# A change to a kernel

A Trainium2 kernel in Tile. Each change is traced through the code before it is run; then its result is given, and at the end why.

## The inputs

From the reference program:

~~~python
D_MODEL = 2048
BATCH = 1
SEQ = 256
DEPTH = 2
N_MIXERS = 2
N_CONF = (DEPTH + 1) // 2
N_MAMBA = DEPTH // 2
CONF_KERNEL = 31
D_FF = 4 * D_MODEL
MB_EXPAND = 2
D_INNER = MB_EXPAND * D_MODEL
MB_HEADDIM = 64
MB_HEADS = D_INNER // MB_HEADDIM
MB_GROUPS = 8
MB_HPG = MB_HEADS // MB_GROUPS
MB_STATE = 128
MB_CONV = 4
MB_CHUNK = 128
MB_CONV_CH = D_INNER + 2 * MB_GROUPS * MB_STATE
MB_IN_COLS = 2 * D_INNER + 2 * MB_GROUPS * MB_STATE + MB_HEADS
EPS = 1e-6
kernel_name = "hybrid_conformer_conv_mamba2_ssd_adaln"
_drawn_inputs = setup_inputs
def setup_inputs(seed: int = 0) -> dict:
    key = jax.random.key(seed)
    ks = jax.random.split(key, 32)
    f32 = jnp.float32
    def nrm(k, shape, scale):
        return jax.random.normal(k, shape, f32) * scale
    dt0 = jnp.exp(jax.random.uniform(ks[20], (N_MAMBA, MB_HEADS), f32, np.log(1e-3), np.log(1e-1)))
    dt_bias = dt0 + jnp.log(-jnp.expm1(-dt0))
    a_log = jnp.log(jax.random.uniform(ks[21], (N_MAMBA, MB_HEADS), f32, 1.0, 16.0))
    return {
        "x": nrm(ks[0], (BATCH, SEQ, D_MODEL), 1.0),
        "c": nrm(ks[1], (BATCH, D_MODEL), 1.0),
        "w_mod": nrm(ks[2], (DEPTH, D_MODEL, 6 * D_MODEL), 0.5 * D_MODEL ** -0.5),
        "b_mod": nrm(ks[3], (DEPTH, 6 * D_MODEL), 0.02),
        "norm_mix_g": 1.0 + nrm(ks[4], (DEPTH, D_MODEL), 0.02),
        "norm_mlp_g": 1.0 + nrm(ks[5], (DEPTH, D_MODEL), 0.02),
        "final_norm_g": 1.0 + nrm(ks[6], (D_MODEL,), 0.02),
        "cf_w_pw1": nrm(ks[7], (N_CONF, D_MODEL, 2 * D_MODEL), D_MODEL ** -0.5),
        "cf_b_pw1": nrm(ks[8], (N_CONF, 2 * D_MODEL), 0.02),
        "cf_w_dw": nrm(ks[9], (N_CONF, CONF_KERNEL, D_MODEL), CONF_KERNEL ** -0.5),
        "cf_b_dw": nrm(ks[10], (N_CONF, D_MODEL), 0.02),
        "cf_ln_g": 1.0 + nrm(ks[11], (N_CONF, D_MODEL), 0.02),
        "cf_ln_b": nrm(ks[12], (N_CONF, D_MODEL), 0.02),
        "cf_w_pw2": nrm(ks[13], (N_CONF, D_MODEL, D_MODEL), D_MODEL ** -0.5),
        "cf_b_pw2": nrm(ks[14], (N_CONF, D_MODEL), 0.02),
        "mb_w_in": nrm(ks[15], (N_MAMBA, D_MODEL, MB_IN_COLS), D_MODEL ** -0.5),
        "mb_conv_w": nrm(ks[16], (N_MAMBA, MB_CONV, MB_CONV_CH), MB_CONV ** -0.5),
        "mb_conv_b": nrm(ks[17], (N_MAMBA, MB_CONV_CH), 0.02),
        "mb_dt_bias": dt_bias,
        "mb_a_log": a_log,
        "mb_d": 1.0 + nrm(ks[18], (N_MAMBA, MB_HEADS), 0.02),
        "mb_norm_g": 1.0 + nrm(ks[19], (N_MAMBA, D_INNER), 0.02),
        "mb_w_out": nrm(ks[22], (N_MAMBA, D_INNER, D_MODEL), D_INNER ** -0.5),
        "mlp_w1": nrm(ks[23], (DEPTH, D_MODEL, D_FF), D_MODEL ** -0.5),
        "mlp_w2": nrm(ks[24], (DEPTH, D_FF, D_MODEL), D_FF ** -0.5),
    }
def setup_inputs(seed=0):
    import zlib
    import numpy as np
    out = dict(_drawn_inputs(seed))
    spreads = {}
    factors = {'norm_mix_g': 6.126,
     'norm_mlp_g': 4.384,
     'final_norm_g': 7.93,
     'cf_b_pw1': 8.0,
     'cf_b_dw': 6.936,
     'cf_ln_g': 8.0,
     'cf_ln_b': 8.0,
     'cf_b_pw2': 8.0,
     'mb_conv_b': 54.687,
     'mb_d': 64.0,
     'mb_norm_g': 64.0}
    for name, (base, spread) in spreads.items():
        noise = np.random.default_rng([zlib.crc32(name.encode()), seed]).standard_normal(out[name].shape)
        drawn = base * np.exp(spread * noise) if base else spread * noise
        out[name] = __import__('jax').numpy.asarray(drawn.astype(out[name].dtype))
    for name, factor in factors.items():
        out[name] = (out[name] * factor).astype(out[name].dtype)
    return out
~~~

## The kernel

This version passes the check below. Parts that the changes do not touch are left out, as marked.

~~~python
import numpy as np
from contextlib import ExitStack
import concourse.bass as bass
import concourse.tile as tile
from concourse import mybir
from concourse.masks import make_identity
F32 = mybir.dt.float32
F32R = mybir.dt.float32r
AF = mybir.ActivationFunctionType
ALU = mybir.AluOpType
PSUM = bass.MemoryType.PSUM
DRAM = bass.MemoryType.DRAM
P = 128
T = 256
D = 2048
NT = D // P
FF = 8192
TAPS = 31
HEADS = 64
GROUPS = 8
Q = 128
EPS = 1e-6
NEG = -1.0e30
SH1, SC1, G1, SH2, SC2, G2 = range(6)
def spread(n, slots):
    return [(i + 1) * n // slots - i * n // slots for i in range(slots)]
AHEAD, AHEAD_IN, AHEAD_OUT = 150, 200, 300
AHEAD_EMPTY = 60
AHEAD_GLU, AHEAD_CHAIN, AHEAD_NORM = 40, 400, 200
LATER = (G1, SC2, SH2, G2)
RATE_PW1 = spread(8, 20)
BETWEEN = 4, 6
RATE_PW2 = [2, 1, 1, 1] + spread(13, 12)
RATE_OPEN = spread(12, 12)
RATE_MLP = spread(80, 116) + [0] * 50
RATE_OUT = spread(24, 32)
FIRST = 3
OPEN = 3
ACT_TAPS = 24
DIAG, PE_TAPS, FEW_TAPS = 3, 15, 12
EARLY = [(0, G1, g) for g in range(4)] + [(0, s, g) for g in range(4) for s in (SC2, SH2)]
PE_GROUPS = {(0, G1, g) for g in range(4)} | {(0, SC2, 0)}
_FIELDS = [
    ("c", 16), ("b_mod", 192), ("norm_mix_g", 32), ("norm_mlp_g", 32), ("final_g", 16),
    ("b_pw1", 32), ("w_dw", 16 * TAPS), ("b_dw", 16), ("ln_g", 16), ("ln_b", 16), ("b_pw2", 16),
    ("conv_w", 48 * 4), ("conv_b", 48), ("d_skip", 32), ("norm_g", 32), ("dt_bias", 1), ("a_log", 1),
]
OFF = {}
# ... lines 49 to 52 left out
NPAR = _o
def _cols(v):
    return np.asarray(v).reshape(-1, P).T
def _tiles(w, cols=512, kt=4):
    k, n = w.shape
    return np.ascontiguousarray(
        w.reshape(k // (kt * P), kt, P, n // cols, cols).transpose(3, 0, 2, 1, 4))
# ... lines 60 to 83 left out
    wm = a["w_mod"].reshape(2, D, 6, NT, P)
# ... lines 85 to 88 left out
    diag = np.zeros((DIAG, P, PE_TAPS, P), f)
# ... lines 90 to 106 left out
OUT_SHAPE = (2, P, D)
def unlayout(o):
    return np.ascontiguousarray(o.reshape(1, T, D))
def lag(n):
    for _ in range(n):
        yield
class Trunk:
    def __init__(self, ctx, nc, tc, a):
        self.nc, self.tc, self.a = nc, tc, a
        pool = lambda n, **kw: ctx.enter_context(tc.tile_pool(name=n, **kw))
        self.one = pool("one", bufs=1)
        self.big = pool("big", bufs=1)
        self.wp = pool("wp", bufs=1)
        self.tp = pool("tp", bufs=2)
        self.mm = pool("mm", bufs=6, space=PSUM)
        self.ms = pool("ms", bufs=2, space=PSUM)
        self.dr = pool("dr", bufs=1, space=DRAM)
        self.uid = 0
        self.jobs = []
        self.todo = []
        self.ahead = AHEAD
        self.ring, self.rings = 0, ("wm", "hid", "hid")
        self.mod = {}
        self.rows_left = []
        self.prologue()
    def nm(self, s):
        self.uid += 1
        return f"{s}_{self.uid}"
    def t(self, tag, shape, dt=F32, bufs=None):
        kw = {} if bufs is None else {"bufs": bufs}
        return self.tp.tile(shape, dt, tag=tag, name=self.nm(tag), **kw)
    def b(self, tag, shape, dt=F32, bufs=4):
        return self.big.tile(shape, dt, tag=tag, name=self.nm(tag), bufs=bufs)
    def bank(self, pool, tag):
        return pool.tile([P, 512], F32, tag=tag, name=self.nm(tag))
    def col(self, field, i, n=1):
        o = OFF[field] + i
        return self.par[:, o:o + n]
    def const(self, name, shape):
        return self.one.tile(shape, F32, tag=name, name=name)
    def prologue(self):
        nc, a = self.nc, self.a
        self.h = [self.b("h", [P, 4, T]) for _ in range(4)]
        self.par = self.const("par", [P, NPAR])
        scb = self.const("scb", [P, D])
        self.scb = scb
        self.ones = self.const("ones", [P, P])
        nc.gpsimd.memset(self.ones, 1.0)
        nc.sync.dma_start(out=scb, in_=a["crow"].broadcast_to([P, D]))
        nc.scalar.dma_start(out=self.par, in_=a["par"])
        for g in range(4):
            nc.sync.dma_start(out=self.h[g], in_=a["xT"][g])
        for i in range(2):
            v = scb[:, i * 1024:(i + 1) * 1024]
            nc.scalar.activation(out=v, in_=v, func=AF.Silu)
        self.scol = self.const("scol", [P, NT])
        nc.scalar.activation(out=self.scol, in_=self.col("c", 0, NT), func=AF.Silu)
        self.ident = self.const("ident", [P, P])
        make_identity(nc, self.ident)
        self.mask = self.const("mask", [P, Q])
        nc.gpsimd.memset(self.mask, 0.0)
        nc.gpsimd.affine_select(out=self.mask, in_=self.mask, pattern=[[1, Q]],
                                compare_op=ALU.is_ge, fill=NEG, base=0, channel_multiplier=-1)
        self.eps = self.const("eps", [P, 1])
        nc.gpsimd.memset(self.eps, EPS)
        self.sel = self.t("bT", [P, T], bufs=1)[:, :P]
        nc.gpsimd.memset(self.sel, 0.0)
        for t in range(4):
            nc.gpsimd.memset(self.sel[32 * t:32 * t + 1, :], 1.0)
    def mod_tile(self, layer, seg, kg):
        key = (layer, seg, kg)
        if key not in self.mod:
            self.mod[key] = self.one.tile([P, 4], F32, tag=f"mod{layer}{seg}{kg}",
                                          name=f"mod{layer}{seg}{kg}")
        return self.mod[key]
    def gemv(self, layer, seg, ct, halves=False):
        nc = self.nc
        self.ring += 1
        tag = self.rings[self.ring % len(self.rings)]
        w = self.b(tag, [P, D], bufs=4 if tag == "hid" else 2)
        self.stream(w, self.a["wmT"][layer, seg, ct])
        g, i = divmod(ct, 4)
        m = self.mod_tile(layer, seg, g)
        if (layer, seg, g) in PE_GROUPS:
            if i == 0:
                self.row_sums = self.bank(self.mm, "mm")
            for t in range(4):
                kt = 4 * i + t
                self.pe = nc.tensor.matmul(
                    self.row_sums[32 * t:32 * t + 32, :], lhsT=self.scol[:, kt:kt + 1].broadcast_to([P, 32]),
                    rhs=w[:, t * 512:(t + 1) * 512], start=i == 0, stop=i == 3, skip_group_check=True).ins
            if i == 3:
                row = self.t("t2", [P, 512], bufs=3)
                nc.scalar.copy(out=row, in_=self.row_sums)
                self.rows_left.append((row, m, layer, seg, g))
                if len(self.rows_left) > 1:
                    self.columns()
            return
        nc.vector.scalar_tensor_tensor(out=w, in0=w, scalar=1.0, in1=self.scb, op0=ALU.mult,
                                       op1=ALU.mult, accum_out=m[:, i:i + 1])
        if halves and i == 1:
            self.mod_done(layer, seg, g, 0, 2)
        elif i == 3:
            self.mod_done(layer, seg, g, 2 if halves else 0, 4)
    def columns(self):
        nc = self.nc
        row, m, layer, seg, g = self.rows_left.pop(0)
        ps = self.bank(self.mm, "mm")
        with self.tc.issue_after(self.pe):
            for j in range(4):
                nc.tensor.matmul(ps[:, j:j + 1], lhsT=row[:, j * P:(j + 1) * P], rhs=self.sel[:, :1],
                                 start=j == 0, stop=True, skip_group_check=True)
        nc.scalar.copy(out=m, in_=ps[:, :4])
        self.mod_done(layer, seg, g)
    def mod_done(self, layer, seg, kg, i0=0, i1=4):
        nc = self.nc
        m = self.mod_tile(layer, seg, kg)[:, i0:i1]
        n = i1 - i0
        nc.gpsimd.tensor_tensor(out=m, in0=m, in1=self.col("b_mod", (layer * 6 + seg) * NT + 4 * kg + i0, n),
                                op=ALU.add)
        if seg in (SC1, SC2):
            g = "norm_mix_g" if seg == SC1 else "norm_mlp_g"
            nc.gpsimd.tensor_scalar(out=m, in0=m, scalar1=1.0, scalar2=1.0, op0=ALU.add, op1=ALU.mult)
            nc.gpsimd.tensor_tensor(out=m, in0=m, in1=self.col(g, layer * NT + 4 * kg + i0, n), op=ALU.mult)
    def queue_mod(self, layer, *segs):
        self.jobs += [(layer, s, ct) for s in segs for ct in range(NT)]
    def pump(self, n):
        for _ in range(n):
            if self.jobs:
                self.gemv(*self.jobs.pop(0))
    def need(self, layer, *segs, kg=3):
        while any(j[0] == layer and j[1] in segs and j[2] < 4 * kg + 4 for j in self.jobs):
            self.pump(1)
    def stream(self, dst, src):
        self.tc.keep_in_program_order(self.nc.sync.dma_start(out=dst, in_=src))
    def load_w(self, src):
        w = self.wp.tile([P, 4, 512], F32, tag="w32", name=self.nm("w32"), bufs=3)
        self.stream(w, src)
        return w
    def split_w(self, w):
        nc = self.nc
        out = []
        for i in range(2):
            s = slice(2 * i, 2 * i + 2)
            wh = self.wp.tile([P, 2, 512], F32R, tag="wh", name=self.nm("wh"), bufs=3)
            wl = self.wp.tile([P, 2, 512], F32R, tag="wl", name=self.nm("wl"), bufs=3)
            nc.scalar.copy(out=wh, in_=w[:, s, :])
            nc.vector.tensor_tensor(out=wl, in0=w[:, s, :], in1=wh.bitcast(F32), op=ALU.subtract)
            out.append((wh, wl))
        return out
    def products(self, bank, w, x, k, t, cs, single, start, stop):
        def mm(out, lhsT, rhs, **kw):
            self.pe = self.nc.tensor.matmul(out, lhsT=lhsT, rhs=rhs, skip_group_check=True, **kw).ins
        wh, wl = w
        if single:
            mm(bank, wh[:, k, cs], x[:, t, :T], start=start, stop=False)
            mm(bank, wh[:, k, cs], x[:, t, T:], start=False, stop=False)
            mm(bank, wl[:, k, cs], x[:, t, :T], start=False, stop=stop)
        else:
            mm(bank, wh[:, k, cs], x[:, t, :], start=start, stop=False)
            mm(bank[:, T:], wl[:, k, cs], x[:, t, :T], start=False, stop=stop)
    def block(self, src, rhs, evac, pump=None, single=False, ahead=None):
        banks = [self.bank(self.mm, "mm") for _ in range(4)]
        if single:
            banks = [v[:, :T] for v in banks]
        for g in range(4):
            w = self.load_w(src[g])
            if pump:
                self.pump(pump(g))
            with self.tc.high_priority(self.ahead if ahead is None else ahead):
                parts = self.split_w(w)
            for i, hl in enumerate(parts):
                for j in range(4):
                    cs = slice(j * P, (j + 1) * P)
                    for k in range(2):
                        t = 2 * i + k
                        self.products(banks[j], hl, rhs[g], k, t, cs, single, g == 0 and t == 0, g == 3 and t == 3)
                    if g == 3 and i == 1:
                        evac(j, [banks[j]] if single else [banks[j][:, T:], banks[j][:, :T]])
                    if j % 2:
                        self.step()
    def block_t(self, src, rhs, evac):
        banks = [self.bank(self.mm, "mm") for _ in range(2)]
        mm = self.nc.tensor.matmul
# ... lines 291 to 315 left out
    def outer(self, srcs, make, evac, pump):
        banks = [[self.bank(self.mm, "mm") for _ in range(2)] for _ in srcs]
        for g in range(4):
            x = make(g)
            for b, src in enumerate(srcs):
                w = self.load_w(src[g])
                with self.tc.issue_after(self.split):
                    self.pump(pump(g))
                with self.tc.high_priority(self.ahead if g or b else 0):
                    parts = self.split_w(w)
                for i, hl in enumerate(parts):
                    for j in (0, 2, 1, 3):
                        o = banks[b][j % 2][:, (j // 2) * T:(j // 2 + 1) * T]
                        for k in range(2):
                            t = 2 * i + k
                            self.products(o, hl, x, k, t, slice(j * P, (j + 1) * P), True,
                                          g == 0 and t == 0 and j < 2, g == 3 and t == 3)
                        if g == 3 and i == 1 and j >= 2:
                            for q in (j - 2, j):
                                evac(b, q, [banks[b][j - 2][:, (q // 2) * T:(q // 2 + 1) * T]])
    def total(self, parts):
        if len(parts) == 1:
            return parts[0]
        s = self.t("lo", [P, T], bufs=2)
        self.nc.scalar.copy(out=s, in_=parts[0])
        self.nc.vector.tensor_add(s, parts[1], s)
        return s
    def split_x(self, dst, t, src, bias=None):
        nc = self.nc
        hi, lo = dst[:, t, :T], dst[:, t, T:]
        if bias is None:
            nc.scalar.copy(out=hi, in_=src)
            ins = nc.vector.tensor_tensor(out=lo, in0=src, in1=hi.bitcast(F32), op=ALU.subtract)
        else:
            nc.scalar.activation(out=hi, in_=src, func=AF.Identity, bias=bias)
            ins = nc.vector.scalar_tensor_tensor(out=lo, in0=src, scalar=bias, in1=hi.bitcast(F32),
                                                 op0=ALU.add, op1=ALU.subtract)
        return ins.ins
    def rstd_bcast(self, sums, n):
        nc = self.nc
        ps = self.bank(self.ms, "ms")[:, :T]
        for i, s in enumerate(sums):
            nc.tensor.matmul(ps, lhsT=self.ones, rhs=s, start=i == 0, stop=i == len(sums) - 1)
        r = self.t("t2", [P, T], bufs=3)
        nc.scalar.activation(out=r, in_=ps, func=AF.Sqrt, scale=1.0 / n, bias=self.eps)
        nc.vector.reciprocal(r, r)
        return r
    def rstd_cols(self, sums, n):
        nc = self.nc
        ps = self.bank(self.ms, "ms")
        for i, s in enumerate(sums):
            for q in range(2):
                nc.tensor.matmul(ps[:, q:q + 1], lhsT=s[:, q * P:(q + 1) * P], rhs=self.ones[:, :1],
                                 start=i == 0 and q == 0, stop=i == len(sums) - 1, skip_group_check=True)
        r = self.t("rcol", [P, 2])
        nc.scalar.activation(out=r, in_=ps[:, :2], func=AF.Sqrt, scale=1.0 / n, bias=self.eps)
        nc.vector.reciprocal(r, r)
        return r
    def spread(self, r):
        nc = self.nc
        dg = self.t("diag", [P, 2, P], bufs=1)
        ps = self.bank(self.ms, "ms")
        for q in range(2):
            nc.vector.tensor_scalar_mul(out=dg[:, q, :], in0=self.ident, scalar1=r[:, q:q + 1])
            nc.tensor.matmul(ps[:, q * P:(q + 1) * P], lhsT=self.ones, rhs=dg[:, q, :], start=True, stop=True)
        return ps[:, :T]
    def square_sum(self, sums, src, fold=True):
        nc = self.nc
        if len(sums) == 2 and fold:
            nc.vector.tensor_add(sums[0], sums[0], sums[1])
            sums = sums[:1]
        sq = self.t("sq" if sums else "ssum", [P, T], bufs=4 if sums else 1)
        nc.scalar.activation(out=sq, in_=src, func=AF.Square)
        return sums + [sq]
    def modulate(self, r, layer, sc, sh, g):
        ug = self.b("u", [P, 4, 2 * T], F32R)
        for t in range(4):
            m = self.t("nrm", [P, T], bufs=2)
            self.nc.vector.scalar_tensor_tensor(
                out=m, in0=self.h[g][:, t, :], scalar=self.mod_tile(layer, sc, g)[:, t:t + 1],
                in1=r, op0=ALU.mult, op1=ALU.mult)
            self.split = self.split_x(ug, t, m, self.mod_tile(layer, sh, g)[:, t:t + 1])
        return ug
    def conformer(self):
        nc, a = self.nc, self.a
        ss = []
        for g in range(4):
            sq = self.b("acc", [P, 4, T], bufs=5)
            for t in range(4):
                nc.scalar.activation(out=sq[:, t, :], in_=self.h[g][:, t, :], func=AF.Square)
                ss.append(sq[:, t, :])
        r = self.rstd_bcast(ss, D)
        room = [self.b("u", [P, 8 * T]) for _ in range(4)]
        u = [v[:, :4 * T].rearrange("p (k t) -> p k t", k=4) for v in room]
        W = T + TAPS - 1
# ... lines 411 to 413 left out
        dd = [self.b("acc", [P, 4, T], bufs=5) for _ in range(4)]
        st = {"m0": None, "sq": [], "sums": None}
        def vectors(g, t0, t1):
            for t in range(t0, t1):
                m = self.t("nrm", [P, T], bufs=2)
                nc.vector.scalar_tensor_tensor(
                    out=m, in0=self.h[g][:, t, :], scalar=self.mod_tile(0, SC1, g)[:, t:t + 1],
                    in1=r, op0=ALU.mult, op1=ALU.mult)
                nc.scalar.activation(out=u[g][:, t, :], in_=m, func=AF.Identity,
                                     bias=self.mod_tile(0, SH1, g)[:, t:t + 1])
        def glu(ct, bank):
            with self.tc.high_priority(AHEAD_GLU):
                sg = self.t("a", [P, T], bufs=3)
# ... lines 427 to 430 left out
        def conv(ct):
            vp = vpad[ct % 12]
            few = ct >= NT - DIAG
            k0, k1 = (PE_TAPS, PE_TAPS + FEW_TAPS) if few else (0, ACT_TAPS)
            def products(p4, k):
                for q in range(4):
                    nc.scalar.activation(out=p4[:, q, :], in_=vp[:, k + q:k + q + T], func=AF.Identity,
                                         scale=self.col("w_dw", ct * TAPS + k + q),
                                         bias=self.col("b_dw", ct) if k + q == k0 else 0.0)
                return p4
            four = lambda tag: self.wp.tile([P, 4, T], F32, tag=tag, name=self.nm("taps"), bufs=3)
            if few:
                i = ct - (NT - DIAG)
                part = (self.bank(self.mm, "mm") if i else self.bank(self.ms, "ms"))[:, :T]
                with self.tc.issue_after(self.pe):
                    for k in range(PE_TAPS):
                        nc.tensor.matmul(part, lhsT=diag[i][:, k, :], rhs=vp[:, k:k + T], start=k == 0,
                                         stop=k == PE_TAPS - 1)
            wide = products(four("wh"), k0)
            for k in range(k0 + 4, k1, 4):
                nc.vector.tensor_add(wide, wide, products(four("wl"), k))
            for k in range(k1, TAPS):
                o = wide[:, k % 4, :]
                nc.vector.scalar_tensor_tensor(out=o, in0=vp[:, k:k + T], scalar=self.col("w_dw", ct * TAPS + k),
                                               in1=o, op0=ALU.mult, op1=ALU.add)
            if few:
                nc.vector.tensor_add(wide[:, 0, :], part, wide[:, 0, :])
            nc.vector.tensor_add(wide[:, :2, :], wide[:, :2, :], wide[:, 2:, :])
            y = wide[:, 0, :]
            nc.vector.tensor_add(y, y, wide[:, 1, :])
            return y
        def close(ct, y):
            d = dd[ct // 4][:, ct % 4, :]
            if ct == 0:
                ps = self.bank(self.ms, "ms")
                with self.tc.issue_after(self.pe):
                    nc.tensor.matmul(ps[:, :T], lhsT=self.ones, rhs=y, start=True, stop=True)
                st["m0"] = self.t("ssum", [P, T], bufs=1)
                nc.scalar.mul(out=st["m0"], in_=ps[:, :T], mul=1.0 / P)
            nc.vector.tensor_sub(d, y, st["m0"])
            tag = (("sq", 4), ("lo", 2), ("nrm", 2))[0 if ct // 4 % 2 == 0 else 1 + ct % 2]
            sq = self.t(tag[0], [P, T], bufs=tag[1])
            nc.scalar.activation(out=sq, in_=d, func=AF.Square)
            st["sq"].append((d, sq))
        def moments(g):
            if g == 0:
                st["sums"] = self.bank(self.ms, "ms")
            with self.tc.issue_after(self.pe):
                for e in range(2):
                    for j in range(4):
                        nc.tensor.matmul(st["sums"][32 * j:32 * j + 32, e * T:(e + 1) * T], lhsT=self.ones[:, :32],
                                         rhs=st["sq"][4 * g + j][e], start=g == 0 and e == 0, stop=g == 2,
                                         skip_group_check=True)
        def native(blocks, done, pump=None, hook=None):
            banks = [[self.bank(self.mm, "mm") for _ in range(2)] for _ in blocks]
            ws = [None] * len(blocks)
            def load(i, g):
                ws[i] = self.load_w(a["pw1"][blocks[i], g])
            def products(i, g, t0, t1):
                b, w = blocks[i], ws[i]
                order = [(j, t) for t in range(t0, t1) for j in range(4)] if g == 0 else [
                    (j, t) for j in (0, 2, 1, 3) for t in range(t0, t1)]
                for j, t in order:
                    o = banks[i][j % 2][:, (j // 2) * T:(j // 2 + 1) * T]
                    self.pe = nc.tensor.matmul(o, lhsT=w[:, t, j * P:(j + 1) * P], rhs=u[g][:, t, :],
                                               start=g == 0 and t == 0 and j < 2, stop=g == 3 and t == 3,
                                               skip_group_check=True).ins
                    if g == 3 and t == 3 and j >= 2:
                        done(2 * b + j - 2, banks[i][j - 2])
            if len(blocks) == 1:
                for g in range(4):
                    if hook and g == 2:
                        hook()
                    load(0, g)
                    self.pump(pump(g))
                    products(0, g, 0, 4)
                return
            vec = lambda n: [self.gemv(0, s, 4 * n[0] + n[1], halves=n[0] == 3) for s in (SC1, SH1)]
            for t in range(4):
                vec((0, t))
            vectors(0, 0, 4)
            for g in range(3):
                for i in range(3):
                    load(i, g)
                    products(i, g, 0, 4)
                    if i < 2:
                        vec((g + 1, i))
                if g < 2:
                    for t in (2, 3):
                        vec((g + 1, t))
                    vectors(g + 1, 0, 4)
            vectors(3, 0, 2)
            for i in range(3):
                if i:
                    vec((3, 1 + i))
                load(i, 3)
                products(i, 3, 0, 2)
            vectors(3, 2, 4)
            for i in range(3):
                products(i, 3, 2, 4)
        native(list(range(FIRST)), glu)
        self.jobs += [(l, s, 4 * g + i) for l, s, g in EARLY for i in range(4)]
        rate = iter(RATE_PW1)
        pump = lambda g: next(rate)
        y = conv(0)
        native([FIRST], glu, pump=pump, hook=lambda: close(0, y))
        ct = 1
        for b in range(FIRST + 1, 8):
            for _ in range(3):
                close(ct, conv(ct))
                ct += 1
            if b >= 6:
                moments(b - 6)
            if b == 7:
                self.rings = ("wm",)
                diag = []
                for i in range(DIAG):
                    diag.append(self.b("hid", [P, PE_TAPS, P]))
                    self.stream(diag[i], a["diag"][i])
            native([b], glu, pump=pump)
        with self.tc.issue_after(st["gate"]):
            nc.scalar.activation(out=self.t("rcol", [P, 2])[:, :1], in_=self.eps, func=AF.Sqrt)
        self.pump(BETWEEN[0])
        close(ct, conv(ct))
        ct += 1
        moments(2)
        rows = self.t("t2", [P, 2 * T], bufs=3)
        nc.scalar.copy(out=rows, in_=st["sums"])
        ps = self.bank(self.mm, "mm")
        with self.tc.issue_after(self.pe):
            nc.tensor.matmul(ps, lhsT=self.sel, rhs=rows, start=True, stop=False, skip_group_check=True)
        while ct < NT:
            close(ct, conv(ct))
            ct += 1
        with self.tc.high_priority(AHEAD_CHAIN):
            for i in range(12, NT):
                for e in range(2):
                    self.pe = nc.tensor.matmul(ps[:, e * T:(e + 1) * T], lhsT=self.ones, rhs=st["sq"][i][e], start=False,
                                               stop=i == NT - 1, skip_group_check=True).ins
            mean, var, msq = (self.t("a", [P, T], bufs=3) for _ in range(3))
            nc.vector.tensor_scalar_mul(out=mean, in0=ps[:, :T], scalar1=1.0 / D)
# ... lines 572 to 579 left out
        for g in range(4):
            with self.tc.high_priority(AHEAD_CHAIN if g == 0 else AHEAD_NORM):
# ... lines 582 to 585 left out
                for t in range(4):
                    ct, d = 4 * g + t, dd[g][:, t, :]
                    if not g:
                        nc.vector.tensor_sub(d, d, mean)
                        nc.vector.tensor_mul(d, d, var)
                    nc.scalar.activation(out=d, in_=d, func=AF.Silu, scale=self.col("ln_g", ct),
                                         bias=self.col("ln_b", ct))
                    last = self.split_x(vg, t, d)
                v.append(vg)
        self.rings = ("wm", "hid", "hid")
        with self.tc.issue_after(self.pe):
            self.pump(BETWEEN[1])
        rate = iter(RATE_PW2)
        def pump(g):
            n = next(rate)
            if g == 2:
                while self.rows_left:
                    self.columns()
            with self.tc.issue_after(last):
                self.pump(n)
            return 0
        st = {"ss": []}
        gate = lambda b: self.mod_tile(0, G1, b)
        for b in range(4):
            self.need(0, G1, kg=b)
            gb = self.t("gb", [P, 4], bufs=2)
            nc.gpsimd.tensor_tensor(out=gb, in0=gate(b), in1=self.col("b_pw2", 4 * b, 4), op=ALU.mult)
            for j in range(4):
                hj = self.h[b][:, j, :]
                nc.scalar.activation(out=hj, in_=hj, func=AF.Identity, bias=gb[:, j:j + 1])
            self.block(a["pw2"][b], v, self.into_h(st, b, gate), pump=pump, single=True)
        return st["ss"]
    def into_h(self, st, b, gate, after=None):
        nc = self.nc
        g = lambda j: gate(b)[:, j:j + 1]
        h = lambda j: self.h[b][:, j, :]
        if "acc" in st:
            for j in range(4):
                nc.vector.scalar_tensor_tensor(out=h(j), in0=st["acc"][b][:, j, :], scalar=g(j), in1=h(j),
                                               op0=ALU.mult, op1=ALU.add)
        def evac(j, parts):
            for v in parts:
                nc.vector.scalar_tensor_tensor(out=h(j), in0=v, scalar=g(j), in1=h(j), op0=ALU.mult, op1=ALU.add)
            st["ss"] = self.square_sum(st["ss"], h(j), fold=b < 3 or j < 2)
            if after:
                after(4 * b + j, h(j))
        return evac
    def into_acc(self, st, b, first):
        nc = self.nc
        def evac(j, parts):
            if first and j == 0:
                st["acc"][b] = self.b("acc", [P, 4, T], bufs=5)
            o = st["acc"][b][:, j, :]
            for i, v in enumerate(parts):
                if first and i == 0:
                    nc.scalar.copy(out=o, in_=v)
                else:
                    nc.vector.tensor_add(o, v, o)
        return evac
    def mlp(self, layer, ss, pump=None, after=None, first=None):
        nc, a = self.nc, self.a
        r = self.rstd_bcast(ss, D)
        u = []
        st = {"acc": [None] * 4, "ss": []}
        gate = lambda b: self.mod_tile(layer, G2, b)
        self.sq_row = self.t("mom", [P, 2, 4], bufs=1)
        def make(g):
            self.need(layer, SC2, SH2, kg=g)
            u.append(self.modulate(r, layer, SC2, SH2, g))
            return u[g]
        for c in range(4):
            hid = [None] * 4
            def act(b, j, parts):
                if hid[b] is None:
                    self.rings = ("wm",)
                    hid[b] = self.b("hid", [P, 4, 2 * T], F32R)
                s = self.total(parts)
                q = self.t("a", [P, T], bufs=3)
# ... lines 664 to 715 left out
    def into_rows(self, b, last):
        nc = self.nc
        def evac(q, bank):
            h = self.ht[q][:, b * 512:(b + 1) * 512]
            v = self.t("t2", [P, 512], bufs=3)
            nc.vector.tensor_mul(v, bank, self.gate_row[b])
            if not last:
                nc.gpsimd.tensor_tensor(out=h, in0=h, in1=v, op=ALU.add)
                return
            nc.vector.tensor_add(h, h, v)
            nc.scalar.activation(out=v, in_=h, func=AF.Square, accum_out=self.sq_row[:, q, b:b + 1])
            nc.vector.tensor_mul(h, h, self.fg_row[b])
        return evac
    def mamba(self, ss):
        nc, a = self.nc, self.a
        self.need(1, SC1, SH1)
        r = self.rstd_bcast(ss, D)
        u = [self.modulate(r, 1, SC1, SH1, g) for g in range(4)]
        self.time_steps(u)
        self.xpad = [self.one.tile([P, 3 + T], F32, tag=f"xpad{i}", name=f"xpad{i}") for i in range(5)]
        for v in self.xpad:
            nc.gpsimd.memset(v[:, :3], 0.0)
        self.nxp = 0
        self.out_hl = [None] * 8
        self.late = [None] * 8
        state, conv = {}, []
        def item(i, parts):
            g, k = divmod(i, 10)
            cur = state.setdefault(g, {})
# ... lines 745 to 782 left out
        self.ahead = AHEAD_IN
# ... lines 784 to 787 left out
        self.ahead = AHEAD_OUT
        st = {"acc": [None] * 4, "ss": []}
        gate = lambda b: self.mod_tile(1, G1, b)
        rate = iter(RATE_OUT)
        pump = lambda g: next(rate)
# ... lines 793 to 800 left out
        self.ahead = AHEAD
        return st["ss"]
    def time_steps(self, u):
        nc, a = self.nc, self.a
        H = HEADS
        w = self.wp.tile([P, NT, P], F32, tag="w32", name=self.nm("w32"), bufs=3)
        self.stream(w, a["wdt"])
        bank = self.bank(self.mm, "mm")
        for i in range(2):
            s8 = slice(8 * i, 8 * i + 8)
            wh = self.wp.tile([P, 8, P], F32R, tag="wh", name=self.nm("wh"), bufs=3)
            wl = self.wp.tile([P, 8, P], F32R, tag="wl", name=self.nm("wl"), bufs=3)
# ... lines 813 to 822 left out
        slots = iter(range(8))
# ... lines 824 to 831 left out
        na = self.one.tile([H, 1], F32, tag="na", name="na")
# ... lines 833 to 860 left out
        self.ac_d = self.dr.tile([H, T], F32, tag="ac_d", name="ac_d")
        self.eac_d = self.dr.tile([H, Q], F32, tag="eac_d", name="eac_d")
        nc.gpsimd.dma_start(out=self.ac_d, in_=ac)
        nc.gpsimd.dma_start(out=self.eac_d, in_=eac)
        ps = self.bank(self.ms, "ms")
        for i, src in enumerate((dt[:, :Q], dt[:, Q:], wend, ac[:, :Q], ac[:, Q:])):
            nc.tensor.transpose(ps[:, i * H:(i + 1) * H], src, self.ident[:H, :H])
        self.rows = self.one.tile([P, 3, H], F32, tag="rows", name="rows")
        nc.vector.tensor_copy(out=self.rows, in_=ps[:, :3 * H].rearrange("p (a h) -> p a h", a=3))
        self.nac = self.one.tile([P, 2, H], F32, tag="nac", name="nac")
# ... lines 871 to 881 left out
        nc.scalar.copy(out=cbs, in_=cb[:, :T])
# ... lines 883 to 886 left out
        nc.scalar.copy(out=c["brow"], in_=br[:, :P])
# ... lines 888 to 908 left out
        row = lambda i: (self.rows[:, i, h0:h0 + 8].rearrange("p (h o) -> p h o", o=1)
                         .broadcast_to([P, 8, 64]))
# ... lines 911 to 926 left out
        nc.scalar.copy(out=state, in_=sp)
# ... lines 928 to 985 left out
        ss = self.conformer()
        self.queue_mod(0, G2)
        self.queue_mod(1, SC1, SH1, *LATER)
        rate, first = iter(RATE_MLP), iter(RATE_OPEN)
        ss = self.mlp(0, ss, pump=lambda g: next(rate), first=lambda g: next(first))
        ss = self.mamba(ss)
        self.mlp(1, ss, pump=lambda g: 1)
# ... lines 993 to 1004 left out
def build(nc, tc, a, out):
    with ExitStack() as ctx:
        Trunk(ctx, nc, tc, a).run(out)
def kernel(**inputs):
# ... lines 1009 to 1013 left out
    a = {n: nc.dram_tensor(n, v.shape, mybir.dt.from_np(v.dtype), kind="ExternalInput").ap()
         for n, v in arrays.items()}
    out = nc.dram_tensor("out", OUT_SHAPE, F32, kind="ExternalOutput").ap()
# ... lines 1017 to 1021 left out
~~~

## The check

Each version is built for the chip and then run in the instruction-level simulator with its race detector on. The run must end, and the outputs must be finite and agree with the reference within bounds. A version can fail by a data race, a semaphore race, a deadlock, NaN or inf, wrong values, a read of memory that it has not written, or a refusal by the build. The simulator fills memory that was never written with NaN and refuses most reads of bytes that still belong to an earlier tile. Tile gives a tile its slot at its first write; tiles of one tag take their slots in the order in which the code first writes them, while other ready work may be reordered; a deadlock over slots is found when the kernel is built.

## Change 1, to the kernel above

~~~diff
--- before.py
+++ after.py
@@ -1,5 +1,5 @@
 import numpy as np
-from contextlib import ExitStack
+from contextlib import ExitStack, nullcontext
 import concourse.bass as bass
 import concourse.tile as tile
 from concourse import mybir
@@ -28,18 +28,21 @@
 AHEAD_EMPTY = 60
 AHEAD_GLU, AHEAD_CHAIN, AHEAD_NORM = 40, 400, 200
 LATER = (G1, SC2, SH2, G2)
-RATE_PW1 = spread(8, 20)
-BETWEEN = 4, 6
-RATE_PW2 = [2, 1, 1, 1] + spread(13, 12)
-RATE_OPEN = spread(12, 12)
+RATE_PW1 = spread(12, 20)
+BETWEEN = 6
+RATE_PW2 = [1, 1, 1, 1, 1, 1, 1, 1, 1, 1, 2, 1, 2, 1, 0, 0]
+CHANGE = (0, SC2, 2)
+RATE_OPEN = [1, 0, 1, 2, 2, 1, 1, 1, 1, 0, 1, 1]
 RATE_MLP = spread(80, 116) + [0] * 50
 RATE_OUT = spread(24, 32)
 FIRST = 3
 OPEN = 3
 ACT_TAPS = 24
-DIAG, PE_TAPS, FEW_TAPS = 3, 15, 12
-EARLY = [(0, G1, g) for g in range(4)] + [(0, s, g) for g in range(4) for s in (SC2, SH2)]
-PE_GROUPS = {(0, G1, g) for g in range(4)} | {(0, SC2, 0)}
+DIAG, PE_TAPS, FEW_TAPS = 2, 13, 12
+EARLY = [(0, G1, g) for g in range(4)] + [
+    (0, SC2, 0), (0, SH2, 0), (0, SC2, 1), (0, SH2, 1), (0, SH2, 2), CHANGE, (0, SH2, 3), (0, SC2, 3)]
+PE_GROUPS = {(0, G1, g) for g in range(4)} | {(0, SC2, 0), CHANGE, (0, SH2, 3)}
+WAIT = 3
 _FIELDS = [
     ("c", 16), ("b_mod", 192), ("norm_mix_g", 32), ("norm_mlp_g", 32), ("final_g", 16),
     ("b_pw1", 32), ("w_dw", 16 * TAPS), ("b_dw", 16), ("ln_g", 16), ("ln_b", 16), ("b_pw2", 16),
@@ -128,6 +131,8 @@
         self.ring, self.rings = 0, ("wm", "hid", "hid")
         self.mod = {}
         self.rows_left = []
+        self.act = None
+        self.side = self.mm, "mm"
         self.prologue()
     def nm(self, s):
         self.uid += 1
@@ -152,13 +157,15 @@
         self.scb = scb
         self.ones = self.const("ones", [P, P])
         nc.gpsimd.memset(self.ones, 1.0)
-        nc.sync.dma_start(out=scb, in_=a["crow"].broadcast_to([P, D]))
+        row = self.b("wm", [1, D], bufs=2)
+        nc.sync.dma_start(out=row, in_=a["crow"])
         nc.scalar.dma_start(out=self.par, in_=a["par"])
         for g in range(4):
             nc.sync.dma_start(out=self.h[g], in_=a["xT"][g])
-        for i in range(2):
-            v = scb[:, i * 1024:(i + 1) * 1024]
-            nc.scalar.activation(out=v, in_=v, func=AF.Silu)
+        for i in range(4):
+            ps = self.bank(self.mm, "mm")
+            nc.tensor.matmul(ps, lhsT=self.ones[:1, :], rhs=row[:, i * 512:(i + 1) * 512], start=True, stop=True)
+            nc.scalar.activation(out=scb[:, i * 512:(i + 1) * 512], in_=ps, func=AF.Silu)
         self.scol = self.const("scol", [P, NT])
         nc.scalar.activation(out=self.scol, in_=self.col("c", 0, NT), func=AF.Silu)
         self.ident = self.const("ident", [P, P])
@@ -179,7 +186,7 @@
             self.mod[key] = self.one.tile([P, 4], F32, tag=f"mod{layer}{seg}{kg}",
                                           name=f"mod{layer}{seg}{kg}")
         return self.mod[key]
-    def gemv(self, layer, seg, ct, halves=False):
+    def gemv(self, layer, seg, ct, parts=((0, 4),)):
         nc = self.nc
         self.ring += 1
         tag = self.rings[self.ring % len(self.rings)]
@@ -189,7 +196,7 @@
         m = self.mod_tile(layer, seg, g)
         if (layer, seg, g) in PE_GROUPS:
             if i == 0:
-                self.row_sums = self.bank(self.mm, "mm")
+                self.row_sums = self.bank(*self.side)
             for t in range(4):
                 kt = 4 * i + t
                 self.pe = nc.tensor.matmul(
@@ -197,21 +204,18 @@
                     rhs=w[:, t * 512:(t + 1) * 512], start=i == 0, stop=i == 3, skip_group_check=True).ins
             if i == 3:
                 row = self.t("t2", [P, 512], bufs=3)
-                nc.scalar.copy(out=row, in_=self.row_sums)
-                self.rows_left.append((row, m, layer, seg, g))
-                if len(self.rows_left) > 1:
-                    self.columns()
+                with self.tc.issue_after(self.act) if self.act else nullcontext():
+                    nc.scalar.copy(out=row, in_=self.row_sums)
+                self.rows_left.append([self.row_sums, row, m, layer, seg, g, 0])
             return
         nc.vector.scalar_tensor_tensor(out=w, in0=w, scalar=1.0, in1=self.scb, op0=ALU.mult,
                                        op1=ALU.mult, accum_out=m[:, i:i + 1])
-        if halves and i == 1:
-            self.mod_done(layer, seg, g, 0, 2)
-        elif i == 3:
-            self.mod_done(layer, seg, g, 2 if halves else 0, 4)
+        for i0, i1 in parts:
+            if i + 1 == i1:
+                self.mod_done(layer, seg, g, i0, i1)
     def columns(self):
         nc = self.nc
-        row, m, layer, seg, g = self.rows_left.pop(0)
-        ps = self.bank(self.mm, "mm")
+        ps, row, m, layer, seg, g, _ = self.rows_left.pop(0)
         with self.tc.issue_after(self.pe):
             for j in range(4):
                 nc.tensor.matmul(ps[:, j:j + 1], lhsT=row[:, j * P:(j + 1) * P], rhs=self.sel[:, :1],
@@ -234,9 +238,18 @@
         for _ in range(n):
             if self.jobs:
                 self.gemv(*self.jobs.pop(0))
+        for v in self.rows_left:
+            v[-1] += 1
+        if self.rows_left and self.rows_left[0][-1] > WAIT:
+            self.columns()
     def need(self, layer, *segs, kg=3):
         while any(j[0] == layer and j[1] in segs and j[2] < 4 * kg + 4 for j in self.jobs):
             self.pump(1)
+        while any(v[3] == layer and v[4] in segs and v[5] <= kg for v in self.rows_left):
+            self.columns()
+    def first(self, layer, seg, g):
+        take = lambda j: j[0] == layer and j[1] == seg and j[2] // 4 == g
+        self.jobs = [j for j in self.jobs if take(j)] + [j for j in self.jobs if not take(j)]
     def stream(self, dst, src):
         self.tc.keep_in_program_order(self.nc.sync.dma_start(out=dst, in_=src))
     def load_w(self, src):
@@ -265,16 +278,17 @@
         else:
             mm(bank, wh[:, k, cs], x[:, t, :], start=start, stop=False)
             mm(bank[:, T:], wl[:, k, cs], x[:, t, :T], start=False, stop=stop)
-    def block(self, src, rhs, evac, pump=None, single=False, ahead=None):
+    def block(self, src, rhs, evac, pump=None, single=False, ahead=None, there=()):
         banks = [self.bank(self.mm, "mm") for _ in range(4)]
         if single:
             banks = [v[:, :T] for v in banks]
         for g in range(4):
-            w = self.load_w(src[g])
+            w, parts = there[g] if g < len(there) else (self.load_w(src[g]), None)
             if pump:
                 self.pump(pump(g))
-            with self.tc.high_priority(self.ahead if ahead is None else ahead):
-                parts = self.split_w(w)
+            if parts is None:
+                with self.tc.high_priority(self.ahead if ahead is None else ahead):
+                    parts = self.split_w(w)
             for i, hl in enumerate(parts):
                 for j in range(4):
                     cs = slice(j * P, (j + 1) * P)
@@ -321,7 +335,7 @@
                 w = self.load_w(src[g])
                 with self.tc.issue_after(self.split):
                     self.pump(pump(g))
-                with self.tc.high_priority(self.ahead if g or b else 0):
+                with self.tc.high_priority(self.ahead):
                     parts = self.split_w(w)
                 for i, hl in enumerate(parts):
                     for j in (0, 2, 1, 3):
@@ -344,22 +358,22 @@
         nc = self.nc
         hi, lo = dst[:, t, :T], dst[:, t, T:]
         if bias is None:
-            nc.scalar.copy(out=hi, in_=src)
+            self.hi = nc.scalar.copy(out=hi, in_=src).ins
             ins = nc.vector.tensor_tensor(out=lo, in0=src, in1=hi.bitcast(F32), op=ALU.subtract)
         else:
-            nc.scalar.activation(out=hi, in_=src, func=AF.Identity, bias=bias)
+            self.hi = nc.scalar.activation(out=hi, in_=src, func=AF.Identity, bias=bias).ins
             ins = nc.vector.scalar_tensor_tensor(out=lo, in0=src, scalar=bias, in1=hi.bitcast(F32),
                                                  op0=ALU.add, op1=ALU.subtract)
         return ins.ins
     def rstd_bcast(self, sums, n):
         nc = self.nc
+        r = self.rstd_cols(sums, n)
+        dg = self.t("diag", [P, 2, P], bufs=1)
+        nc.vector.tensor_tensor(out=dg, in0=self.ident.rearrange("p (o k) -> p o k", o=1).broadcast_to([P, 2, P]),
+                                in1=r.rearrange("p (q o) -> p q o", o=1).broadcast_to([P, 2, P]), op=ALU.mult)
         ps = self.bank(self.ms, "ms")[:, :T]
-        for i, s in enumerate(sums):
-            nc.tensor.matmul(ps, lhsT=self.ones, rhs=s, start=i == 0, stop=i == len(sums) - 1)
-        r = self.t("t2", [P, T], bufs=3)
-        nc.scalar.activation(out=r, in_=ps, func=AF.Sqrt, scale=1.0 / n, bias=self.eps)
-        nc.vector.reciprocal(r, r)
-        return r
+        nc.tensor.matmul(ps, lhsT=self.ones, rhs=dg.rearrange("p q k -> p (q k)"), start=True, stop=True)
+        return ps
     def rstd_cols(self, sums, n):
         nc = self.nc
         ps = self.bank(self.ms, "ms")
@@ -404,7 +418,12 @@
             for t in range(4):
                 nc.scalar.activation(out=sq[:, t, :], in_=self.h[g][:, t, :], func=AF.Square)
                 ss.append(sq[:, t, :])
-        r = self.rstd_bcast(ss, D)
+        ps = self.bank(self.ms, "ms")[:, :T]
+        for i, v in enumerate(ss):
+            nc.tensor.matmul(ps, lhsT=self.ones, rhs=v, start=i == 0, stop=i == NT - 1)
+        r = self.t("t2", [P, T], bufs=3)
+        nc.scalar.activation(out=r, in_=ps, func=AF.Sqrt, scale=1.0 / D, bias=self.eps)
+        nc.vector.reciprocal(r, r)
         room = [self.b("u", [P, 8 * T]) for _ in range(4)]
         u = [v[:, :4 * T].rearrange("p (k t) -> p k t", k=4) for v in room]
         W = T + TAPS - 1
@@ -505,29 +524,32 @@
                     self.pump(pump(g))
                     products(0, g, 0, 4)
                 return
-            vec = lambda n: [self.gemv(0, s, 4 * n[0] + n[1], halves=n[0] == 3) for s in (SC1, SH1)]
+            def vec(g, t):
+                for s in (SC1, SH1):
+                    self.gemv(0, s, 4 * g + t, ((0, 2), (2, 3), (3, 4)) if g == 3 else ((0, 4),))
             for t in range(4):
-                vec((0, t))
+                vec(0, t)
             vectors(0, 0, 4)
             for g in range(3):
                 for i in range(3):
                     load(i, g)
                     products(i, g, 0, 4)
                     if i < 2:
-                        vec((g + 1, i))
+                        vec(g + 1, i)
                 if g < 2:
                     for t in (2, 3):
-                        vec((g + 1, t))
+                        vec(g + 1, t)
                     vectors(g + 1, 0, 4)
             vectors(3, 0, 2)
+            vec(3, 2)
+            vectors(3, 2, 3)
             for i in range(3):
-                if i:
-                    vec((3, 1 + i))
                 load(i, 3)
-                products(i, 3, 0, 2)
-            vectors(3, 2, 4)
-            for i in range(3):
-                products(i, 3, 2, 4)
+            vec(3, 3)
+            vectors(3, 3, 4)
+            for t0, t1 in ((0, 2), (2, 3), (3, 4)):
+                for i in range(3):
+                    products(i, 3, t0, t1)
         native(list(range(FIRST)), glu)
         self.jobs += [(l, s, 4 * g + i) for l, s, g in EARLY for i in range(4)]
         rate = iter(RATE_PW1)
@@ -542,7 +564,7 @@
             if b >= 6:
                 moments(b - 6)
             if b == 7:
-                self.rings = ("wm",)
+                self.rings = ("wm", "hid")
                 diag = []
                 for i in range(DIAG):
                     diag.append(self.b("hid", [P, PE_TAPS, P]))
@@ -550,18 +572,19 @@
             native([b], glu, pump=pump)
         with self.tc.issue_after(st["gate"]):
             nc.scalar.activation(out=self.t("rcol", [P, 2])[:, :1], in_=self.eps, func=AF.Sqrt)
-        self.pump(BETWEEN[0])
-        close(ct, conv(ct))
-        ct += 1
         moments(2)
-        rows = self.t("t2", [P, 2 * T], bufs=3)
-        nc.scalar.copy(out=rows, in_=st["sums"])
+        while ct < NT:
+            close(ct, conv(ct))
+            ct += 1
+            if ct == NT - 1:
+                rows = self.t("t2", [P, 2 * T], bufs=3)
+                nc.scalar.copy(out=rows, in_=st["sums"])
         ps = self.bank(self.mm, "mm")
         with self.tc.issue_after(self.pe):
             nc.tensor.matmul(ps, lhsT=self.sel, rhs=rows, start=True, stop=False, skip_group_check=True)
-        while ct < NT:
-            close(ct, conv(ct))
-            ct += 1
+        there = [(self.load_w(a["pw2"][0, g]), None) for g in range(3)]
+        with self.tc.high_priority(AHEAD):
+            there[0] = there[0][0], self.split_w(there[0][0])
         with self.tc.high_priority(AHEAD_CHAIN):
             for i in range(12, NT):
                 for e in range(2):
@@ -588,21 +611,22 @@
                     if not g:
                         nc.vector.tensor_sub(d, d, mean)
                         nc.vector.tensor_mul(d, d, var)
-                    nc.scalar.activation(out=d, in_=d, func=AF.Silu, scale=self.col("ln_g", ct),
-                                         bias=self.col("ln_b", ct))
+                    silu = nc.scalar.activation(out=d, in_=d, func=AF.Silu, scale=self.col("ln_g", ct),
+                                                bias=self.col("ln_b", ct)).ins
                     last = self.split_x(vg, t, d)
+                if g == 0:
+                    self.act = self.hi
                 v.append(vg)
+        with self.tc.issue_after(silu):
+            nc.scalar.activation(out=self.t("rcol", [P, 2])[:, :1], in_=self.eps, func=AF.Sqrt)
+        self.side = self.ms, "ms"
+        with self.tc.issue_after(self.pe):
+            self.pump(BETWEEN)
         self.rings = ("wm", "hid", "hid")
-        with self.tc.issue_after(self.pe):
-            self.pump(BETWEEN[1])
         rate = iter(RATE_PW2)
         def pump(g):
-            n = next(rate)
-            if g == 2:
-                while self.rows_left:
-                    self.columns()
             with self.tc.issue_after(last):
-                self.pump(n)
+                self.pump(next(rate))
             return 0
         st = {"ss": []}
         gate = lambda b: self.mod_tile(0, G1, b)
@@ -610,10 +634,14 @@
             self.need(0, G1, kg=b)
             gb = self.t("gb", [P, 4], bufs=2)
             nc.gpsimd.tensor_tensor(out=gb, in0=gate(b), in1=self.col("b_pw2", 4 * b, 4), op=ALU.mult)
-            for j in range(4):
-                hj = self.h[b][:, j, :]
-                nc.scalar.activation(out=hj, in_=hj, func=AF.Identity, bias=gb[:, j:j + 1])
-            self.block(a["pw2"][b], v, self.into_h(st, b, gate), pump=pump, single=True)
+            with self.tc.issue_after(self.act):
+                for j in range(4):
+                    hj = self.h[b][:, j, :]
+                    nc.scalar.activation(out=hj, in_=hj, func=AF.Identity, bias=gb[:, j:j + 1])
+            self.block(a["pw2"][b], v, self.into_h(st, b, gate), pump=pump, single=True, there=() if b else there)
+        self.first(*CHANGE)
+        with self.tc.issue_after(self.pe):
+            self.pump(4)
         return st["ss"]
     def into_h(self, st, b, gate, after=None):
         nc = self.nc
@@ -624,9 +652,10 @@
                 nc.vector.scalar_tensor_tensor(out=h(j), in0=st["acc"][b][:, j, :], scalar=g(j), in1=h(j),
                                                op0=ALU.mult, op1=ALU.add)
         def evac(j, parts):
-            for v in parts:
-                nc.vector.scalar_tensor_tensor(out=h(j), in0=v, scalar=g(j), in1=h(j), op0=ALU.mult, op1=ALU.add)
-            st["ss"] = self.square_sum(st["ss"], h(j), fold=b < 3 or j < 2)
+            with self.tc.high_priority(AHEAD_CHAIN if b == 3 else 0):
+                for v in parts:
+                    nc.vector.scalar_tensor_tensor(out=h(j), in0=v, scalar=g(j), in1=h(j), op0=ALU.mult, op1=ALU.add)
+                st["ss"] = self.square_sum(st["ss"], h(j), fold=b < 3 or j < 2)
             if after:
                 after(4 * b + j, h(j))
         return evac
@@ -644,14 +673,16 @@
         return evac
     def mlp(self, layer, ss, pump=None, after=None, first=None):
         nc, a = self.nc, self.a
-        r = self.rstd_bcast(ss, D)
+        with self.tc.high_priority(AHEAD_CHAIN):
+            r = self.rstd_bcast(ss, D)
         u = []
         st = {"acc": [None] * 4, "ss": []}
         gate = lambda b: self.mod_tile(layer, G2, b)
         self.sq_row = self.t("mom", [P, 2, 4], bufs=1)
         def make(g):
             self.need(layer, SC2, SH2, kg=g)
-            u.append(self.modulate(r, layer, SC2, SH2, g))
+            with self.tc.high_priority(0 if g else AHEAD_CHAIN):
+                u.append(self.modulate(r, layer, SC2, SH2, g))
             return u[g]
         for c in range(4):
             hid = [None] * 4
@@ -729,8 +760,12 @@
     def mamba(self, ss):
         nc, a = self.nc, self.a
         self.need(1, SC1, SH1)
-        r = self.rstd_bcast(ss, D)
-        u = [self.modulate(r, 1, SC1, SH1, g) for g in range(4)]
+        u = []
+        with self.tc.high_priority(AHEAD_CHAIN):
+            r = self.rstd_bcast(ss, D)
+        for g in range(4):
+            with self.tc.high_priority(0 if g else AHEAD_CHAIN):
+                u.append(self.modulate(r, 1, SC1, SH1, g))
         self.time_steps(u)
         self.xpad = [self.one.tile([P, 3 + T], F32, tag=f"xpad{i}", name=f"xpad{i}") for i in range(5)]
         for v in self.xpad:
~~~

### Trace

1. Hunks in order.
   - `nullcontext` import.
   - New rates; `DIAG, PE_TAPS` become 2, 13. `EARLY` is reordered; `PE_GROUPS` gains `CHANGE` and `(0, SH2, 3)`.
   - `__init__`: `self.act`, `self.side`.
   - Prologue: `crow` goes into a [1, D] "wm" tile, then four mm banks via `ones[:1, :]`, then `scb`.
   - `gemv`: `parts` replaces `halves`; row sums use `self.side`; `rows_left` entries have seven fields.
   - `columns` reuses the row-sums bank.
   - `pump` ages entries; `need` flushes them; `first` is new.
   - `block` takes `there`; `outer` changes a priority.
   - `split_x` records `self.hi`.
   - `rstd_bcast` returns a PSUM bank.
   - `conformer` has its own rstd, finer `vec`, and new ordering of moments, loads and pumps.
   - `into_h`, `mlp`, `mamba`: priorities.

2. Prologue. `row` has one partition. The matmul has K=1, M=128, N=512 fp32, which is one bank. Each of the four banks has `start=True` and is read by the Silu into 512 columns of `scb`: 4 × 512 = 2048, all written. `ones` is set by the memset before it. `row` is the first "wm" tile; it is released after its fourth matmul and gemv tiles follow. All `scb` columns have a writer.

3. Is the bank in `columns` reused safely? `ps` is `row_sums`. The row copy reads all 512 columns. The new matmuls have `lhsT=row[...]`, so they depend on that copy. `start=j == 0` with M=128 clears the bank's bits in all four quadrants, as the Trainium skill's PSUM page states; j=1..3 then overwrite clear columns. The copy into `m` reads `ps[:, :4]`, all written. Field order `[row_sums, row, m, layer, seg, g, 0]` matches the unpack, and `need` tests `v[3]`, `v[4]`, `v[5]`: layer, seg, g. The indices agree.

4. Job counts. `RATE_PW1` gives 12 jobs over five blocks × 4 = 20 calls: G1 groups 0 to 2. `BETWEEN` gives six: G1 group 3 and half of SC2 group 0. `RATE_PW2` sums to 16 over 16 calls. That makes 34: SC2/SH2 groups 0 and 1, and two tiles of SH2 group 2. `first(*CHANGE)` with `pump(4)` does SC2 group 2. Ten early jobs remain: two of SH2 2, four of SH2 3, four of SC2 3. `RATE_OPEN` sums to 12. No iterator runs short.

5. Could ms deadlock with two slots? In `BETWEEN`, G1 3 and SC2 0 take ms after `sums` and the `part` of ct 14. The first `RATE_PW2` call ages G1 2 to 4, which triggers its `columns`; G1 3 follows one call later and SC2 0 one call after that. `CHANGE` then takes one slot with age 1. `rstd_cols` takes the other and releases it after its Sqrt; the broadcast bank `r` takes that slot. Opening calls 1, 0, 1 age `CHANGE` to 2, 3, 4, so `columns` comes out at the third call, and `pump(0)` ages too. SH2 3 begins only at the next group, with `r` in one slot and the freed slot for itself.

6. Does an ordering edge close a cycle there? `CHANGE`'s `columns` follows `self.pe`, a g=0 product. That product needs `modulate` g=0 and so `r`, which needs only the other slot. SH2 3's `columns` follows g=1 or g=2 products, which do not wait for `r` to be released. `need` at g=2 and g=3 would flush any remainder before the read. No cycle follows.

7. mm has six slots. In pw1 two row sums can be live (group 1 starts at call 9, group 0 leaves at call 10), with two native banks: four. In the first pw2 block there are four banks plus G1 2: five, once `ps` and `part` are read out. This fits.

8. `rstd_bcast` algebra. `rstd_cols` gives r[token, q]. `dg[p,q,k] = ident[p,k]*r[p,q]`, and ones.T @ dg gives r[k,q] at column q*128+k, which is token order. Both DVE inputs are in SBUF with 128 partitions. In `rstd_cols` only the first matmul has start; the q=1 column finds clear bits. `modulate` then reads `in0` from SBUF and `in1=r` from PSUM: one PSUM tensor input, which the PSUM page permits for VectorE. The printed users of `r` are DVE only; other uses in `mlp` or `mamba` would lie in left-out lines.

9. Native first blocks. Group 3: `vec(3,0)` and `vec(3,1)` run in the g=2 loop, closing part (0,2) before `vectors(3, 0, 2)`. `vec(3, 2)` closes (2,3) and `vec(3, 3)` closes (3,4), each before its `vectors`. Every column gets its bias once, and every SC1 column its gain once. Three loads fill the three w32 slots before any g=3 product; they wait only on g=2 products already emitted. `done` fires at t=3, j=2 or 3, after both halves of that bank.

10. Moments and taps. `moments(2)` uses squares 8 to 11; ct 12 is closed by the end of b=7. `sums` is copied to `rows` after close(14), before the `sel` matmul. `part` is ms for ct 14 and mm for ct 15, so with `sums` ms holds two. Taps: PE 0–12, ACT 13–24, DVE 25–30, total 31. The fill of `diag` is left out beyond its allocation.

11. `there`. Three w32 tiles are loaded; only `there[0]` is split, into two wh and two wl of three slots. `block` splits the others because `parts is None`. The fourth load waits for the release after `there[0]`'s split, already emitted. The conv tap tiles of wh/wl come earlier in the tag. The "hid" tag holds two diag tiles of 13 × 128 × 4 = 6656 bytes and leaves two slots for gemv, so the sync stream proceeds.

12. t2 has three slots: G1 2's row, `rows`, G1 3's row. SC2 0's row needs one, and `rows` frees after the `sel` matmul. `self.act` is set before the first `issue_after(self.act)` in the pw2 blocks; while it is None the conditional takes `nullcontext()`. The edges from `act` and `silu` point backwards in the program, to ACT work that needs none of the later slots.

13. Forecast. No fault survives. The riskiest new access is the long-held row sums in the two-slot ms tag beside the PSUM-resident `r`. It is closed by `if self.rows_left and self.rows_left[0][-1] > WAIT:`, which retires `CHANGE` before SH2 3 starts. Residual risk lies in the left-out lines and in scheduling under the raised priorities. The version is expected to pass.

Verdict before the run: it passes the check (chance of passing: 83 in 100).

### Result

The version passed the check. It also gave the right result on a Trainium2 chip.

## Why change 1 passed

A near version deadlocked:

~~~text
DeadlockException: Deadlock detected!
Tile mm_473_3402 (needed by I-3403, InstMatmult from kernel.py::201) is waiting for a slot of tag 'mm' of pool 'mm' (bufs=6); all of that tag's slots are held by mm_437_3167, mm_438_3168, mm_439_3169, mm_440_3170, mm_441_3171, mm_442_3172.
Tile nrm_520_3822 (needed by I-3823, InstTensorScalarPtr from kernel.py::408) is waiting for a slot of tag 'nrm' of pool 'tp' (bufs=2); all of that tag's slots are held by nrm_518_3814, nrm_519_3818.
Tile wh_536_3919 (needed by I-3921, InstTensorCopy from kernel.py::266) is waiting for a slot of tag 'wh' of pool 'wp' (bufs=3); all of that tag's slots are held by wh_523_3832, wh_525_3836, wh_534_3915.
[cut]
~~~

From that version to this one:

~~~diff
--- before.py
+++ after.py
@@ -133,4 +133,5 @@
         self.rows_left = []
         self.act = None
+        self.side = self.mm, "mm"
         self.prologue()
     def nm(self, s):
@@ -196,5 +197,5 @@
         if (layer, seg, g) in PE_GROUPS:
             if i == 0:
-                self.row_sums = self.bank(self.mm, "mm")
+                self.row_sums = self.bank(*self.side)
             for t in range(4):
                 kt = 4 * i + t
@@ -206,5 +207,5 @@
                 with self.tc.issue_after(self.act) if self.act else nullcontext():
                     nc.scalar.copy(out=row, in_=self.row_sums)
-                self.rows_left.append([row, m, layer, seg, g, 0])
+                self.rows_left.append([self.row_sums, row, m, layer, seg, g, 0])
             return
         nc.vector.scalar_tensor_tensor(out=w, in0=w, scalar=1.0, in1=self.scb, op0=ALU.mult,
@@ -215,6 +216,5 @@
     def columns(self):
         nc = self.nc
-        row, m, layer, seg, g, _ = self.rows_left.pop(0)
-        ps = self.bank(self.mm, "mm")
+        ps, row, m, layer, seg, g, _ = self.rows_left.pop(0)
         with self.tc.issue_after(self.pe):
             for j in range(4):
@@ -246,5 +246,5 @@
         while any(j[0] == layer and j[1] in segs and j[2] < 4 * kg + 4 for j in self.jobs):
             self.pump(1)
-        while any(v[2] == layer and v[3] in segs and v[4] <= kg for v in self.rows_left):
+        while any(v[3] == layer and v[4] in segs and v[5] <= kg for v in self.rows_left):
             self.columns()
     def first(self, layer, seg, g):
@@ -620,4 +620,5 @@
         with self.tc.issue_after(silu):
             nc.scalar.activation(out=self.t("rcol", [P, 2])[:, :1], in_=self.eps, func=AF.Sqrt)
+        self.side = self.ms, "ms"
         with self.tc.issue_after(self.pe):
             self.pump(BETWEEN)
~~~

The risky place is the MLP opening. `outer` takes `banks = [[self.bank(self.mm, "mm") for _ in range(2)] for _ in srcs]`; three sources (likely `OPEN = 3`, the call being left out) use all six mm slots. Those banks are evacuated only at g == 3. `make(3)` first calls `self.need(layer, SC2, SH2, kg=g)`, and (SH2, 3) is now in `PE_GROUPS`, so its row sums need a PSUM bank while all six are held.

The near version took that bank from mm. Its waiter is `mm_473_3402`, a gemv row-sum matmul, and the holders are the consecutive `mm_437_3167` to `mm_442_3172`. Counting names from 442 (modulate, loads, splits and pumps, with one bank for `CHANGE`'s `columns`) puts the first SH2 3 row-sums tile exactly at 473. The nrm and wh waiters are likely downstream.

`self.side = self.ms, "ms"` with `self.row_sums = self.bank(*self.side)` breaks the cycle, and `columns` reuses that bank through `ps, row, m, layer, seg, g, _ = self.rows_left.pop(0)`. The ms pair suffices: `r` holds one slot, and `CHANGE`'s columns are emitted at the third opening call, before SH2 3 starts at the fourth. The rule, that a tile waits until its tag has a free slot, comes from the message.

The trace in hindsight. The forecast was right. Steps 5 and 6 decided it: `CHANGE` ages to 4 at the third opening call, SH2 3 then takes the freed ms slot beside `r`, and no edge waits on a later group. The gap is in step 7: it counts mm in pw1 and the first pw2 block but omits the opening, where `outer` takes six banks and the near version stuck. Step 13 therefore names the ms pair as the risk without saying why mm could not serve. Steps 5 and 6 rest on the left-out `mlp` call for the use of `RATE_OPEN`; the near run's tile names agree with it. The result settles the residual doubt over raised priorities for this build.

To carry over. When a change interleaves extra accumulations with a phase that holds every slot of a PSUM tag until its last group, check that their banks come from another tag if that last group depends on their result.
